# A change to a kernel

A Trainium2 kernel in Tile for eight cores. Each change is traced through the code before it is run; then its result is given, and at the end why.

## The inputs

From the reference program:

~~~python
D_MODEL = 1024
BATCH = 1
SEQ = 512
DEPTH = 2
EPS = 1e-6
D_FF = 2816
Q_BLOCK = 128
NUM_BUCKETS = 32
MAX_DISTANCE = 1024
ROPE_THETA = 10000.0
NEG_BIG = -1e30
DIFF_HEADS = 4
DIFF_QK_DIM = 32
DIFF_V_DIM = 64
DIL_HEADS = 6
DIL_HEAD_DIM = 64
DIL_PATTERNS = ((128, 1), (512, 4), (2048, 16))
MLA_HEADS = 6
MLA_Q_RANK = 256
MLA_KV_RANK = 128
MLA_NOPE_DIM = 64
MLA_ROPE_DIM = 32
MLA_V_DIM = 64
DIFF_WIDTH = DIFF_HEADS * DIFF_V_DIM
DIL_WIDTH = DIL_HEADS * DIL_HEAD_DIM
MLA_WIDTH = MLA_HEADS * MLA_V_DIM
MIX_WIDTH = DIFF_WIDTH + DIL_WIDTH + MLA_WIDTH
BIAS_HEADS = DIFF_HEADS + DIL_HEADS
IN_SIZES = (DIFF_HEADS * 2 * DIFF_QK_DIM, DIFF_HEADS * 2 * DIFF_QK_DIM, DIFF_WIDTH,
            DIL_WIDTH, DIL_WIDTH, DIL_WIDTH,
            MLA_Q_RANK, MLA_KV_RANK + MLA_ROPE_DIM)
IN_WIDTH = sum(IN_SIZES)
kernel_name = 'hybrid_parallel_diff_dilated_mla_encoder'
_drawn_inputs = setup_float32
def setup_float32(seed: int = 0) -> dict:
    key = jax.random.key(0)
    keys = iter(jax.random.split(key, 32))
    L = DEPTH
    def w(shape, fan_in):
        return jax.random.normal(next(keys), shape, jnp.float32) * fan_in ** -0.5
    def g(shape):
        return 1.0 + 0.05 * jax.random.normal(next(keys), shape, jnp.float32)
    return {
        'x': jax.random.normal(next(keys), (BATCH, SEQ, D_MODEL), jnp.float32),
        'rel_bias': 0.5 * jax.random.normal(next(keys), (NUM_BUCKETS, BIAS_HEADS), jnp.float32),
        'ffn1_norm': g((L, D_MODEL)),
        'ffn1_wg': w((L, D_MODEL, D_FF), D_MODEL),
        'ffn1_wu': w((L, D_MODEL, D_FF), D_MODEL),
        'ffn1_wd': w((L, D_FF, D_MODEL), D_FF),
        'mix_norm': g((L, D_MODEL)),
        'w_in': w((L, D_MODEL, IN_WIDTH), D_MODEL),
        'diff_q_norm': g((L, DIFF_QK_DIM)),
        'diff_k_norm': g((L, DIFF_QK_DIM)),
        'diff_lambda': 0.1 * jax.random.normal(next(keys), (L, 4, DIFF_QK_DIM), jnp.float32),
        'diff_subln': g((L, DIFF_V_DIM)),
        'dil_q_norm': g((L, DIL_HEAD_DIM)),
        'dil_k_norm': g((L, DIL_HEAD_DIM)),
        'mla_q_norm': g((L, MLA_Q_RANK)),
        'mla_q_up': w((L, MLA_Q_RANK, MLA_HEADS * (MLA_NOPE_DIM + MLA_ROPE_DIM)), MLA_Q_RANK),
        'mla_kv_norm': g((L, MLA_KV_RANK)),
        'mla_kv_up': w((L, MLA_KV_RANK, MLA_HEADS * (MLA_NOPE_DIM + MLA_V_DIM)), MLA_KV_RANK),
        'mla_qn': g((L, MLA_NOPE_DIM + MLA_ROPE_DIM)),
        'mla_kn': g((L, MLA_NOPE_DIM + MLA_ROPE_DIM)),
        'w_o': w((L, MIX_WIDTH, D_MODEL), MIX_WIDTH),
        'ffn2_norm': g((L, D_MODEL)),
        'ffn2_wg': w((L, D_MODEL, D_FF), D_MODEL),
        'ffn2_wu': w((L, D_MODEL, D_FF), D_MODEL),
        'ffn2_wd': w((L, D_FF, D_MODEL), D_FF),
    }
def setup_float32(seed=0):
    import zlib
    import numpy as np
    out = dict(_drawn_inputs(seed))
    spreads = {}
    factors = {'diff_q_norm': 2.886,
     'dil_q_norm': 8.0,
     'dil_k_norm': 8.0,
     'mla_q_norm': 8.0,
     'mla_kv_norm': 7.051,
     'mla_qn': 8.0,
     'mla_kn': 8.0}
    for name, (base, spread) in spreads.items():
        noise = np.random.default_rng([zlib.crc32(name.encode()), seed]).standard_normal(out[name].shape)
        drawn = base * np.exp(spread * noise) if base else spread * noise
        out[name] = __import__('jax').numpy.asarray(drawn.astype(out[name].dtype))
    for name, factor in factors.items():
        out[name] = (out[name] * factor).astype(out[name].dtype)
    return out
def setup_inputs():
    return {k: jnp.asarray(v).astype(jnp.bfloat16) for k, v in setup_float32(0).items()}
~~~

## The kernel

This version passes the check below. Parts that the changes do not touch are left out, as marked.

~~~python
import math
import ml_dtypes
import numpy as np
import concourse.bass as bass
import concourse.tile as tile
from concourse import mybir
from concourse.kernels.custom_comms.mesh import (
    tile_mesh_allgather_device,
    tile_mesh_alltoall_device,
)
ALL8 = ("core_a", "core_b", "hbm")
RG = [list(range(8))]
F32 = mybir.dt.float32
F16 = mybir.dt.float16
BF16 = mybir.dt.bfloat16
I32 = mybir.dt.int32
A = mybir.AluOpType
AF = mybir.ActivationFunctionType
AX = mybir.AxisListType
PSUM = bass.MemoryType.PSUM
DRAM = bass.MemoryType.DRAM
D = 1024
S = 512
T = 64
FF = 352
FROWS = (128, 128, 96)
EPS = 1e-6
NEG = -1e30
MAGIC = 1597463007.0
RC = 0.37524658
R1 = -1.25158841 / RC
R0 = 1.87634266 / RC
def input_shard_spec():
    spec = {}
    for p in ("ffn1", "ffn2"):
        spec[p + "_wg"] = (None, None, ALL8)
        spec[p + "_wu"] = (None, None, ALL8)
        spec[p + "_wd"] = (None, ALL8, None)
    return spec
def _t5_bucket(rel):
    n = np.abs(rel)
    nf = np.maximum(n, 1).astype(np.float32)
    large = 8 + (
        np.log(nf / np.float32(8)) / np.float32(math.log(1024 / 8)) * np.float32(8)
    ).astype(np.int32)
    large = np.minimum(large, 15)
    return np.where(rel > 0, 16, 0) + np.where(n < 8, n, large)
# ... lines 48 to 52 left out
    def mult(rel):
        a = np.abs(rel)
        return (
            (a <= 64).astype(int)
            + ((a % 4 == 0) & (a <= 256)).astype(int)
            + (a % 16 == 0).astype(int)
        )
# ... lines 60 to 70 left out
def _groups():
    sel = np.zeros((128, 5, 14), ml_dtypes.bfloat16)
    selt = np.zeros((14, 5, 128), ml_dtypes.bfloat16)
    for k in range(5):
        for p in range(128):
            g = 4 * k + p // 32 if k < 2 else 4 + 2 * k + p // 64
            sel[p, k, g] = 1 / 32 if k < 2 else 1 / 64
            selt[g, k, p] = 1
    return sel, selt
def kernel(tc, ins, outs):
# ... lines 81 to 96 left out
    with ExitStack() as es:
        cpool = es.enter_context(tc.tile_pool(name="const", bufs=1))
        wpool = es.enter_context(tc.tile_pool(name="w", bufs=1))
        apool = es.enter_context(tc.tile_pool(name="act", bufs=2))
        spool = es.enter_context(tc.tile_pool(name="small", bufs=2))
        psA = es.enter_context(tc.tile_pool(name="psA", bufs=5, space=PSUM))
        psS = es.enter_context(tc.tile_pool(name="psS", bufs=3, space=PSUM))
        dpool = es.enter_context(tc.tile_pool(name="dram", bufs=1, space=DRAM))
        def bank(dt=F32):
            return psA.tile([128, 512 if dt == F32 else 1024], dt, name="bank", tag="bank")
        def sbank(dt=F32):
            return psS.tile([128, 512 if dt == F32 else 1024], dt, name="sbank", tag="sbank")
# ... lines 109 to 119 left out
        SYNC = mybir.DependencyInfo(mybir.DependencyClass.Sync, mybir.DependencyReason.DATA)
        xv = ins["x"][0].rearrange("(r c t) d -> c r t d", r=8, c=2)
        xn = apool.tile([128, 4, D], BF16, name="xn", tag="kmall0", bufs=1)
        def load_x(i):
            nc.sync.dma_start(out=xn[:, i, :], in_=xv[i // 2, (i % 2) * 4 : (i % 2) * 4 + 4])
        load_x(0)
        load_x(1)
        identh = cpool.tile([128, 128], F16, name="identh")
        nc.sync.dma_start(out=identh[:], in_=idh_d[:, :])
        grow = cpool.tile([48, 128], BF16, name="grow")
        for i, n in enumerate(("ffn1_norm", "mix_norm", "ffn2_norm")):
            nc.sync.dma_start(
                out=grow[i * 16 : (i + 1) * 16, :],
                in_=ins[n][:, :].rearrange("l (a p) -> (l a) p", p=128),
            )
        hrow = cpool.tile([20, 128], BF16, name="hrow")
        nc.gpsimd.memset(hrow[:], 1.0)
        def rows(k, name, c0, n, rep):
            nc.gpsimd.dma_start(
                out=hrow[2 * k : 2 * k + 2, 0 : n * rep].rearrange("l (r n) -> l r n", r=rep),
                in_=ins[name][:, c0 : c0 + n].unsqueeze(1).broadcast_to([2, rep, n]),
            )
# ... lines 142 to 151 left out
        rg = cpool.tile([128, 2, 32], BF16, name="rg")
        lamrow = cpool.tile([128, 2, 128], BF16, name="lamrow")
        for h, n in enumerate(("mla_qn", "mla_kn")):
            nc.gpsimd.dma_start(
                out=rg[h * 64 : h * 64 + 64, :, :],
# ... lines 157 to 162 left out
        def wdma(gate, out, in_):
            i = nc.sync.dma_start(out=out, in_=in_)
            if gate is not None:
                tc.add_manual_dep(i.ins, gate.ins.name, SYNC, reason="weight load pacing")
            return i
        def load_ffn(l, p, gate, between=None):
            wg = wpool.tile([128, 8, FF], BF16, name="wg", tag="wg", bufs=2)
            wu = wpool.tile([128, 8, FF], BF16, name="wu", tag="wu", bufs=2)
            wd = wpool.tile([128, 3, D], BF16, name="wd", tag="wd", bufs=2)
            wdma(gate, wg[:], ins[p + "_wg"][l].rearrange("(a p) f -> p a f", p=128))
            if between is not None:
                between()
            wdma(gate, wu[:], ins[p + "_wu"][l].rearrange("(a p) f -> p a f", p=128))
            w = ins[p + "_wd"][l]
            wdma(gate, wd[:, 0:2, :], w[0:256, :].rearrange("(a p) f -> p a f", p=128))
            wdma(gate, wd[0:96, 2, :], w[256:352, :])
            return wg, wu, wd
        WIN_PARTS = ((256, 512), (1152, 1536), (1920, 2336), (0, 256), (768, 1152), (512, 768), (1536, 1920))
        def win_tile():
            return wpool.tile([128, 8, 2336], BF16, name="win", tag="win", bufs=1)
        def load_win(win, l, parts, gate):
            src = ins["w_in"][l].rearrange("(a p) f -> p a f", p=128)
            for i in parts:
                lo, hi = WIN_PARTS[i]
                wdma(gate, win[:, :, lo:hi], src[:, :, lo:hi])
        def load_ups(l, gate):
            qup = wpool.tile([128, 2, 576], BF16, name="qup", tag="qup", bufs=1)
            wdma(gate, qup[:], ins["mla_q_up"][l].rearrange("(a p) f -> p a f", p=128))
            kvup = wpool.tile([128, 768], BF16, name="kvup", tag="kvup", bufs=1)
            wdma(gate, kvup[:], ins["mla_kv_up"][l])
            return qup, kvup
        def wo_tile():
            return wpool.tile([128, 8, D], BF16, name="wo", tag="wo", bufs=1)
        def load_wo(wo, l, part, gate):
            w = ins["w_o"][l]
            if part == 0:
                wdma(gate, wo[:, 0:5, :], w[0:640, :].rearrange("(a p) f -> p a f", p=128))
            else:
                wdma(gate, wo[:, 5:8, :], w[640:1024, :].rearrange("(a p) f -> p a f", p=128))
        tbl = cpool.tile([33, 10], BF16, name="tbl")
        ohb = apool.tile([33, 575], BF16, name="ohb", tag="junk", bufs=1)
        def small():
            load_x(2)
            load_x(3)
            nc.vector.memset(tbl[:], NEG)
            nc.sync.dma_start(out=tbl[0:32, :], in_=ins["rel_bias"][:, :])
            nc.vector.memset(tbl[32:33, 0:4], 0.0)
            nc.sync.dma_start(out=ohb[:], in_=oh_d[bass.ds(pid, 1), :, :].rearrange("a p f -> (a p) f"))
        ffn_w = load_ffn(0, "ffn1", None, small)
        bias_a = cpool.tile([128, 4, 512], BF16, name="bias_a")
        bias_b = cpool.tile([128, 3, 512], BF16, name="bias_b")
        skew = dpool.tile([10, 575], BF16, name="skew")
        sk = skew[:]
        def skewed(h0, n, step=1):
            return bass.AP(tensor=sk.tensor, offset=sk.offset + h0 * 575, ap=[[1, T], [step * 575, n], [1, 512]])
        def bias_table():
            diag = apool.tile([10, 575], BF16, name="diag", tag="diag", bufs=1)
            ps = sbank()
            nc.tensor.matmul(ps[0:10, 0:512], tbl[:], ohb[:, 0:512], start=True, stop=True)
            nc.vector.tensor_copy(diag[:, 0:512], ps[0:10, 0:512])
            ps = sbank()
            nc.tensor.matmul(ps[0:10, 0:63], tbl[:], ohb[:, 512:575], start=True, stop=True)
            nc.vector.tensor_copy(diag[:, 512:575], ps[0:10, 0:63])
            nc.sync.dma_start(out=skew[:], in_=diag[:])
            for h in range(2):
                nc.sync.dma_start(out=bias_a[h * 64 : h * 64 + 64, :, :], in_=skewed(0, 4))
                nc.sync.dma_start(out=bias_b[h * 64 : h * 64 + 64, :, :], in_=skewed(4 + h, 3, 2))
        win = win_tile()
        load_win(win, 0, (0, 1, 2), None)
        xin = apool.tile([T, D], BF16, name="xin", tag="mxg", bufs=1)
        nc.sync.dma_start(out=xin[:], in_=ins["x"][0][bass.ds(pid * T, T), :])
        ident = cpool.tile([128, 128], F32, name="ident")
        nc.sync.dma_start(out=ident[:], in_=id_d[:, :])
        flip = cpool.tile([128, 128], BF16, name="flip")
        nc.sync.dma_start(out=flip[:], in_=flip_d[:, :])
        cs = cpool.tile([128, 32], F32, name="cs")
        nc.sync.dma_start(out=cs[:], in_=cs_d[bass.ds(pid, 1), :, :].rearrange("a p f -> (a p) f"))
        lmh = cpool.tile([128, 512], F16, name="lmh")
        nc.sync.dma_start(out=lmh[:], in_=lm_d[bass.ds(pid, 1), :, :].rearrange("a p f -> (a p) f"))
        sel5 = cpool.tile([128, 5, 14], BF16, name="sel5")
        nc.sync.dma_start(out=sel5[:], in_=sel_d[:, :, :])
        selt = cpool.tile([14, 5, 128], BF16, name="selt")
        nc.sync.dma_start(out=selt[:], in_=selt_d[:, :, :])
        load_win(win, 0, (3, 4), None)
        identb = cpool.tile([128, 128], BF16, name="identb")
        nc.vector.tensor_copy(identb[:], identh[:])
        gcol = cpool.tile([128, 48], F32, name="gcol")
# ... lines 250 to 252 left out
        onesb = cpool.tile([128, 128], BF16, name="onesb")
        nc.vector.memset(onesb[:], 1.0 / D)
        onesc = cpool.tile([128, 3], BF16, name="onesc")
        for i, n in enumerate((D, 256, 128)):
            nc.vector.memset(onesc[:, i : i + 1], 1.0 / n)
        last_w = [None]
        def rsqrt_steps(v, shape, tag):
            z = spool.tile(shape, F32, name="nz", tag=tag + "z")
            w = spool.tile(shape, F32, name="nw", tag=tag + "w")
            e = nc.vector
            last_w[0] = w
            return z, [
                lambda: e.tensor_scalar(z[:].bitcast(I32), v.bitcast(I32), -0.5, MAGIC, op0=A.mult, op1=A.add),
                lambda: e.tensor_tensor(w[:], z[:], z[:], op=A.mult),
                lambda: e.tensor_tensor(w[:], w[:], v, op=A.mult),
                lambda: e.scalar_tensor_tensor(w[:], w[:], R1, w[:], A.add, A.mult),
                lambda: e.scalar_tensor_tensor(z[:], w[:], R0, z[:], A.add, A.mult),
            ]
        def run(*chains):
            for step in range(max(len(c) for c in chains)):
                for c in chains:
                    if step < len(c):
                        c[step]()
        def rsqrt(v, shape, tag):
            z, steps = rsqrt_steps(v, shape, tag)
            run(steps)
            return z
        def mean_eps(s, scale):
            nc.vector.tensor_scalar(s, s, scale, EPS, op0=A.mult, op1=A.add)
        def norm_x1(c):
            ss4 = spool.tile([128, 2], F32, name="ss4", tag="ss4")
            xj = apool.tile([128, D], BF16, name="xj", tag="ys")
            xk = apool.tile([128, D], BF16, name="xk", tag="ys")
# ... lines 286 to 292 left out
            dr = apool.tile([128, 2, 2, 128], F16, name="dr", tag="e")
# ... lines 294 to 299 left out
        def norm_x2(c, dr):
            hall = apool.tile([128, 8, 256], F16, name="hall", tag="hall")
# ... lines 302 to 323 left out
        xT = cpool.tile([128, 8, T], F32, name="xT")
        hcol = cpool.tile([128, 20], F32, name="hcol")
        def load_xT():
            ps = bank(BF16)
            for a in range(8):
                nc.tensor.transpose(ps[:, a * T : a * T + T], xin[:, a * 128 : a * 128 + 128], identb[0:T, 0:T])
            nc.vector.tensor_copy(xT[:].rearrange("p a t -> p (a t)"), ps[:, 0:512])
            ps = sbank(BF16)
            nc.tensor.transpose(ps[:, 0:20], hrow[:], identb[0:20, 0:20])
            nc.vector.tensor_copy(hcol[:], ps[:, 0:20])
        epsr = cpool.tile([1, 192], BF16, name="epsr")
        nc.vector.memset(epsr[:, 0:128], 1.0)
        nc.vector.memset(epsr[:, 128:192], EPS)
        def H(k, l):
            return hcol[:, 2 * k + l : 2 * k + l + 1]
        def sum_parts(c, yr):
            ps = sbank()
            for r in range(8):
                i = nc.tensor.matmul(ps[:, 0:256], identh[:], yr[:, r, :], start=r == 0, stop=r == 7)
            xs = xT[:, :, c * 32 : c * 32 + 32]
            nc.vector.tensor_tensor(xs, xs, ps[:, 0:256].rearrange("p (a t) -> p a t", a=8), op=A.add)
            return i
        def sum_resid(c):
            ps = sbank()
            nc.tensor.matmul(
                ps[:, 0:256], ident[:], xT[:, :, c * 32 : c * 32 + 32], start=True, stop=False, skip_group_check=True
            )
            return ps
        def sum_more(ps, c, yr):
            for r in range(8):
                i = nc.tensor.matmul(
                    ps[:, 0:256], identh[:], yr[:, r, :], start=False, stop=r == 7, skip_group_check=True
                )
            return i, ps[:, 0:256].rearrange("p (a t) -> p a t", a=8)
        def norm_sq(c, xs=None):
            xs = xT[:, :, c * 32 : c * 32 + 32] if xs is None else xs
            sq = apool.tile([128, 8, 32], BF16, name="sq", tag="hsq")
            nc.scalar.activation(sq[:], xs, AF.Square)
            return sq
        def norm_gain(c, gi, xs=None):
            xs = xT[:, :, c * 32 : c * 32 + 32] if xs is None else xs
            xg = apool.tile([128, 8, 32], F32, name="xg", tag="hxg")
            nc.vector.tensor_tensor(
                xg[:], xs, gcol[:, gi * 8 : gi * 8 + 8].unsqueeze(2).broadcast_to([128, 8, 32]), op=A.mult,
            )
            return xg
        def norm_a(c, gi):
            sq = norm_sq(c)
            return sq, norm_gain(c, gi)
        def norm_b(sq, *between):
            ps = sbank()
            nc.tensor.matmul(ps[:, 0:32], epsr[:, 0:128], epsr[:, 128:160], start=True, stop=False)
            for a in range(8):
                nc.tensor.matmul(ps[:, 0:32], onesb[:], sq[:, a, :], start=False, stop=a == 7)
            r, steps = rsqrt_steps(ps[:, 0:32], [128, 32], "h")
            run(steps, between)
            return r[:].unsqueeze(1).broadcast_to([128, 8, 32])
        def send_h(c, sq, xg, *between):
            r = norm_b(sq, *between)
            if callable(xg):
                xg = xg()
            h = apool.tile([128, 8, 32], F16, name="h", tag="h")
            nc.vector.scalar_tensor_tensor(h[:], xg[:], RC, r, A.mult, A.mult)
            hall = apool.tile([128, 8, 256], F16, name="hall", tag="hall")
            tile_mesh_allgather_device(
                tc, hall[:], h[:].rearrange("p a t -> p (a t)"), "R p f -> S p R f", replica_groups=RG,
                stream=f"c{c}",
            )
            return hall
        def mixer_h(hl, sqx, c, gi, xs):
# ... lines 394 to 401 left out
            hf = apool.tile([128, 8, 32], F32, name="hf", tag="hf")
# ... lines 403 to 405 left out
        def mixer_hl():
            return (
                apool.tile([128, 2, 8, T], F16, name="hl", tag="hl", bufs=1),
                apool.tile([128, 8, T], BF16, name="sqx", tag="sqx", bufs=1),
            )
        def warm(n):
            ps = sbank()
            for _ in range(n):
                nc.tensor.matmul(ps[:], identh[:], lmh[:], start=True, stop=True, skip_group_check=True)
        def none():
            pass
        def ffn_chunk(w, hall, c, hooks, apart=False):
            wg, wu, wd = w
            act = apool.tile([128, 3, 256], F16, name="fact", tag="fact")
            def product(ps, m, g, W):
                for a in range(8):
                    i = nc.tensor.matmul(
                        ps[0 : FROWS[m], g * 256 : g * 256 + 256],
                        W[:, a, m * 128 : m * 128 + FROWS[m]],
                        hall[:, :, a * 32 : a * 32 + 32],
                        start=a == 0,
                        stop=a == 7,
                    )
                return i
            pss = [None] * 3
            if apart:
                pss = [bank() for m in range(3)]
                for m in range(3):
                    product(pss[m], m, 0, wg)
            for m, rows in enumerate(FROWS):
                ps = pss[m]
                if ps is None:
                    ps = bank()
                    product(ps, m, 0, wg)
                st["up"] = product(ps, m, 1, wu)
                t = apool.tile([128, 256], F32, name="ft", tag="ft", bufs=1)
                nc.scalar.activation(t[0:rows], ps[0:rows, 0:256], AF.Tanh, scale=0.5)
                v = apool.tile([128, 256], F32, name="fv", tag="fv", bufs=1)
# ... lines 444 to 448 left out
            ys = apool.tile([128, 8, 8, 32], F16, name="ys", tag="ys")
            pds = [bank() for dp in range(4)]
            def down(dp, ms):
                for dd in range(2):
                    a = dp * 2 + dd
                    for m in ms:
                        nc.tensor.matmul(
                            pds[dp][:, dd * 256 : dd * 256 + 256],
                            wd[0 : FROWS[m], m, a * 128 : a * 128 + 128],
                            act[0 : FROWS[m], m, :],
                            start=m == 0 and dd == 0,
                            stop=m == 2,
                            skip_group_check=True,
                        )
# ... lines 463 to 473 left out
            yr = apool.tile([128, 8, 256], F16, name="yr", tag="yr")
# ... lines 475 to 478 left out
        def mixer_constants():
            rope = cpool.tile([128, 2, 4, 16], F32, name="rope")
            rgf = cpool.tile([128, 2, 32], F32, name="rgf")
            nc.gpsimd.tensor_copy(rgf[:], rg[:])
            for l in range(2):
                for k, (c0, g0) in enumerate(((0, 0), (16, 16), (16, 0), (0, 16))):
                    nc.gpsimd.tensor_tensor(
                        rope[:, l, k, :], cs[:, c0 : c0 + 16], rgf[:, l, g0 : g0 + 16], op=A.mult
                    )
            qgain = cpool.tile([128, 2, 3], F32, name="qgain")
            sel = cpool.tile([128, 2, T], F16, name="sel")
            lamp = cpool.tile([128, 2, 2, 32], F32, name="lamp")
            lams = cpool.tile([128, 4], F32, name="lams")
            lamx = cpool.tile([128, 2], F32, name="lamx")
# ... lines 493 to 497 left out
            for l in range(2):
# ... lines 499 to 506 left out
                )
                for k, s in enumerate((32**-0.5, 64**-0.5, 96**-0.5)):
                    nc.vector.scalar_tensor_tensor(
                        qgain[:, l, k : k + 1], H(2 * k, l), s, H(2 * k + 1, l), A.mult, A.mult
# ... lines 511 to 514 left out
        def mixer(l, hl, sqx, win, ups, wo, sent, landed):
            qup, kvup = ups
            hi, lo = hl[:, 0], hl[:, 1]
            def columns(P, tiles, xs=(hi,)):
                for k, c0 in tiles:
                    for n, x in enumerate(xs):
                        for a in range(8):
                            nc.tensor.matmul(
                                P[:, k * T : k * T + T], win[:, a, c0 : c0 + 128], x[:, a, :],
                                start=n == 0 and a == 0, stop=n == len(xs) - 1 and a == 7,
                            )
            KT = ((0, 256), (1, 384), (2, 1152), (3, 1280), (4, 1408))
            QT = ((0, 0), (1, 128), (2, 768), (3, 896), (4, 1024))
            CT = ((0, 1920), (1, 2176), (2, 2048))
            def square(P, n, tag):
                sq = apool.tile([128, 5, T], BF16, name="sqp", tag="sqp")
                nc.scalar.activation(sq[:, 0:n, :].rearrange("p k t -> p (k t)"), P[:, 0 : n * T], AF.Square)
                return sq
            def plain(P):
                x = apool.tile([128, 320], F32, name="px", tag="dsq")
                nc.scalar.activation(x[:], P[:, 0:320], AF.Copy)
                return x
            def group_means(sq):
                ps = sbank()
                for k in range(5):
                    nc.tensor.matmul(
                        ps[0:14, 0:T], sel5[:, k, :], sq[:, k, :], start=k == 0, stop=False, skip_group_check=True
                    )
                nc.tensor.matmul(
                    ps[0:14, 0:T], epsr[:, 0:14], epsv[:], start=False, stop=True, skip_group_check=True
                )
                return ps
            def group_rsqrt(ms, tag):
                z, steps = rsqrt_steps(ms[0:14, 0:T], [14, T], tag)
                w = last_w[0]
                r = spool.tile([14, 2, T], BF16, name="nr", tag=tag + "r")
                e = nc.vector
                return r, steps[:4] + [
                    lambda: e.scalar_tensor_tensor(r[:, 0, :], w[:], R0, z[:], A.add, A.mult),
                    steps[4],
                    lambda: e.tensor_tensor(r[:, 1, :], z[:], r[:, 0, :], op=A.subtract),
                ]
            def spread(r):
                ps = sbank()
                for k in range(5):
                    for i in range(2):
                        nc.tensor.matmul(
                            ps[:, k * T : k * T + T], selt[:, k, :], r[:, i, :], start=i == 0, stop=i == 1
                        )
                return ps
            PK = bank()
            columns(PK, KT)
            sqk = square(PK, 5, "k")
            xk = plain(PK)
            PQ = bank()
            columns(PQ, QT[0:1])
            pn = sbank()
            nc.tensor.matmul(pn[0:1, 0:T], epsr[:, 0:1], epsr[:, 128:192], start=True, stop=False)
            for a in range(8):
                nc.tensor.matmul(pn[0:1, 0:T], onesc[:, 0:1], sqx[:, a, :], start=False, stop=a == 7)
            epsv = spool.tile([1, T], BF16, name="epsv", tag="epsv")
            nc.vector.tensor_scalar(epsv[:], pn[0:1, 0:T], EPS, None, op0=A.mult)
            columns(PQ, QT[1:2])
            mk = group_means(sqk)
            rk, ksteps = group_rsqrt(mk, "k")
            run(ksteps)
            columns(PQ, QT[2:5])
            sqq = square(PQ, 5, "q")
            xq = plain(PQ)
            PC = bank()
            columns(PC, CT[0:1], (hi, lo))
            mq = group_means(sqq)
            columns(PC, CT[1:2], (hi, lo))
            RK = spread(rk)
            columns(PC, CT[2:3], (hi, lo))
            kT = apool.tile([128, 5, T], F16, name="kT", tag="kT", bufs=1)
            cg = apool.tile([128, 3, T], F32, name="cg", tag="cg", bufs=1)
            chl = apool.tile([128, 2, 3, T], F16, name="chl", tag="chl", bufs=1)
            rq, qsteps = group_rsqrt(mq, "q")
            run(
                qsteps,
                [
                    none,
                    lambda: nc.vector.scalar_tensor_tensor(
                        kT[:].rearrange("p k t -> p (k t)"), xk[:], RC, RK[:, 0:320], A.mult, A.mult
                    ),
                    none,
                    lambda: nc.vector.tensor_tensor(
                        cg[:], PC[:, 0 : 3 * T].rearrange("p (k t) -> p k t", k=3),
                        hcol[:, 12 + l : 18 + l : 2].unsqueeze(2).broadcast_to([128, 3, T]), op=A.mult,
                    ),
                    lambda: nc.scalar.activation(chl[:, 0], cg[:], AF.Copy),
                    none,
                    lambda: nc.vector.tensor_tensor(chl[:, 1], cg[:], chl[:, 0], op=A.subtract),
                ],
            )
            sqc = square(PC, 3, "c")
            kall = apool.tile([128, 8, 320], F16, name="kall", tag="kall", bufs=1)
            tile_mesh_allgather_device(
                tc, kall[:], kT[:].rearrange("p k t -> p (k t)"), "R p f -> S p R f", replica_groups=RG, stream="c0"
            )
            PV = bank()
            def value_columns(d0, s0, n):
                for a in range(8):
                    for h in range(2):
                        nc.tensor.matmul(
                            PV[h * 64 : h * 64 + 64, d0 : d0 + n], hi[:, a, :],
                            win[:, a, s0 + h * n : s0 + h * n + n], start=a == 0, stop=a == 7,
                        )
            value_columns(0, 512, 128)
            value_columns(128, 1536, 192)
            RQ = spread(rq)
            pr = sbank()
            f = dict(start=False, skip_group_check=True)
            nc.tensor.matmul(pr[:, 0:1], epsr[:, 0:128], epsr[:, 128:129], start=True, stop=False, skip_group_check=True)
            for h in range(2):
                rows = slice(h * 64, h * 64 + 64)
                for a in range(8):
                    nc.tensor.matmul(pr[rows, 0:1], sqx[:, a, :], onesc[:, 0:1], stop=a == 7, **f)
                nc.tensor.matmul(pr[rows, 1:2], epsv[:], epsr[:, 0:1], stop=False, **f)
                for k in (1,) if h else (0, 2):
                    nc.tensor.matmul(
                        pr[rows, 1:2], sqc[:, k, :], onesc[:, 1 + h : 2 + h], stop=k > 0, **f
                    )
            for n, x in enumerate((hi, lo)):
                for a in range(8):
                    nc.tensor.matmul(
                        PV[64:128, 320:352], x[:, a, :], win[:, a, 2304:2336], start=n == 0 and a == 0,
                        stop=n == 1 and a == 7,
                    )
            rt, tsteps = rsqrt_steps(pr[:, 0:2], [128, 2], "t")
            tsteps.append(lambda: nc.vector.tensor_scalar(rt[:], rt[:], RC, None, op0=A.mult))
            qT = apool.tile([128, 5, T], F16, name="qT", tag="qT", bufs=1)
            def qstep(b):
                c0, c1 = ((0, 128), (128, 320))[b]
                nc.vector.scalar_tensor_tensor(
                    qT[:].rearrange("p k t -> p (k t)")[:, c0:c1], xq[:, c0:c1], qgain[:, l, b : b + 1],
                    RQ[:, c0:c1], A.mult, A.mult,
                )
            qstep(0)
            qstep(1)
            run(tsteps)
            vd = apool.tile([128, 320], F16, name="vd", tag="vd", bufs=1)
            vdi = nc.scalar.activation(vd[:], PV[:, 0:320], AF.Copy, scale=rt[:, 0:1])
            vdall = apool.tile([128, 8, 320], F16, name="vdall", tag="vdall", bufs=1)
            tile_mesh_allgather_device(
                tc, vdall[:], vd[:], "R (m p) c -> S (R p) m c", sizes=dict(m=8), replica_groups=RG, stream="c1"
            )
            sent(vdi)
            qk = apool.tile([128, 6, 96], F32, name="qk", tag="qk", bufs=1)
            def rotary_copy():
                nc.scalar.activation(
                    qk[64:128, :, 64:96], PV[64:128, 320:352].unsqueeze(1).broadcast_to([64, 6, 32]), AF.Copy,
                    scale=rt[64:128, 0:1],
                )
            vm = apool.tile([128, 6, 64], F16, name="vm", tag="vm", bufs=1)
            sqm = apool.tile([128, 6, 96], F32, name="sqm", tag="junk", bufs=1)
            s6 = spool.tile([128, 6], F32, name="s6", tag="s6")
            ra = apool.tile([128, 4, 6, 16], F32, name="ra", tag="ra", bufs=1)
            qr = apool.tile([128, 6, 32], F32, name="qr", tag="qr", bufs=1)
            pus = []
            def up(b):
                pu = bank()
                pus.append(pu)
                for k in range(2):
                    for a in range(2):
                        nc.tensor.matmul(
                            pu[0:64, 0:288], chl[:, k, 2 * a, :], qup[:, a, b * 288 : b * 288 + 288],
                            start=k == 0 and a == 0, stop=k == 1 and a == 1,
                        )
                    nc.tensor.matmul(
                        pu[64:128, 0:384], chl[:, k, 1, :], kvup[:, b * 384 : b * 384 + 384], start=k == 0, stop=k == 1
                    )
            def halves(b):
                hs = slice(b * 3, b * 3 + 3)
                return hs, pus[b][0:64, 0:288].rearrange("p (h d) -> p h d", h=3), pus[b][64:128, 0:384].rearrange(
                    "p (h d) -> p h d", h=3
                )
            def latent_copies():
                for b in range(2):
                    hs, q, kv = halves(b)
                    nc.scalar.activation(qk[0:64, hs, :], q, AF.Copy, scale=rt[0:64, 1:2])
                for b in (1, 0):
                    hs, q, kv = halves(b)
                    nc.vector.tensor_scalar(qk[64:128, hs, 0:64], kv[:, :, 0:64], rt[64:128, 1:2], None, op0=A.mult)
                for b in range(2):
                    hs = slice(b * 3, b * 3 + 3)
                    nc.scalar.activation(sqm[:, hs, :], qk[:, hs, :], AF.Square, scale=96**-0.5)
                for k in range(4):
                    x0 = 64 if k % 2 == 0 else 80
                    nc.gpsimd.tensor_tensor(
                        ra[:, k], qk[:, :, x0 : x0 + 16],
                        rope[:, l, k, :].unsqueeze(1).broadcast_to([128, 6, 16]), op=A.mult,
                    )
                nc.gpsimd.tensor_tensor(qr[:, :, 0:16], ra[:, 0], ra[:, 1], op=A.subtract)
                nc.gpsimd.tensor_tensor(qr[:, :, 16:32], ra[:, 2], ra[:, 3], op=A.add)
            r6, steps6 = rsqrt_steps(s6[:], [128, 6], "m")
            sums6 = [
                lambda hs=slice(b * 3, b * 3 + 3): nc.vector.tensor_reduce(s6[:, hs], sqm[:, hs, :], AX.X, A.add)
                for b in range(2)
            ]
            steps6 = [lambda: mean_eps(s6[:], 1.0)] + steps6
            def latent_values():
                for b in range(2):
                    hs, q, kv = halves(b)
                    nc.scalar.activation(vm[64:128, hs, :], kv[:, :, 64:128], AF.Copy, scale=rt[64:128, 1:2])
            qn = apool.tile([128, 6, 96], F32, name="qn", tag="qn", bufs=1)
            def latent_norm(b):
                for c0, c1, x in ((0, 64, qk), (64, 96, qr)):
                    hs = slice(b * 3, b * 3 + 3)
                    nc.vector.scalar_tensor_tensor(
                        qn[:, hs, c0:c1], x[:, hs, 0 : c1 - c0], RC,
                        r6[:, hs].unsqueeze(2).broadcast_to([128, 3, c1 - c0]), A.mult, A.mult,
                    )
            qm = apool.tile([96, 2, 6, 64], F16, name="qm", tag="qm", bufs=1)
            km = apool.tile([96, 2, 2, 3, 64], F16, name="km", tag="km", bufs=1)
            kmalls = [apool.tile([96, 8, 384], F16, name="kmall", tag=f"kmall{b}", bufs=1) for b in range(2)]
            vmall = apool.tile([128, 4, 384], F16, name="vmall", tag="ys")
            pms = [None, None]
            def latent_transpose(b):
                pm = bank()
                for j in range(3):
                    nc.tensor.transpose(pm[0:96, j * 128 : j * 128 + 128], qn[:, b * 3 + j, :], ident[:])
                pms[b] = pm[0:96, 0:384].rearrange("p (h c t) -> p h c t", h=3, c=2)
            def latent_keys(b):
                k = pms[b][:, :, 1, :]
                nc.scalar.activation(km[:, b, 0], k, AF.Copy)
                nc.vector.tensor_tensor(km[:, b, 1], k, km[:, b, 0], op=A.subtract)
                tile_mesh_allgather_device(
                    tc, kmalls[b][:], km[:, b].rearrange("p k h t -> p (k h t)"), "R p f -> S p R f", replica_groups=RG,
                    stream=f"c{b}",
                )
            def latent_values_send():
                tile_mesh_allgather_device(
                    tc, vmall[:], vm[64:128].rearrange("p h d -> p (h d)"), "R (m p) c -> S (R p) m c",
                    sizes=dict(m=4), replica_groups=RG, stream="c1",
                )
            def latent_queries(b):
                hs = slice(b * 3, b * 3 + 3)
                q = pms[b][:, :, 0, :]
                nc.scalar.activation(qm[:, 0, hs, :], q, AF.Copy, scale=qgain[0:96, l, 2:3])
                nc.vector.scalar_tensor_tensor(
                    qm[:, 1, hs, :], q, qgain[0:96, l, 2:3], qm[:, 0, hs, :], A.mult, A.subtract
                )
            mixT = apool.tile([128, 8, T], F16, name="mixT", tag="mixT", bufs=1)
            V_ = vdall[:].rearrange("p (h j) c -> p h j c", h=2)
            def korder(b):
                return b.rearrange("q (r j p) -> q j r p", r=8, j=4)
            def kord(k):
                return k.rearrange("d r (j p) -> d j r p", j=4)
            def scores(u):
                ps = bank()
                if u < 4:
                    h, k = u // 2, u % 2
                    nc.tensor.matmul(ps[:], flip[:], korder(bias_a[:, u, :]), start=True, stop=False)
                    for c in range(2):
                        p0 = k * 64 + c * 32
                        nc.tensor.matmul(
                            ps[c * 64 : c * 64 + 64, :], qT[p0 : p0 + 32, h, :],
                            kord(kall[p0 : p0 + 32, :, h * 64 : h * 64 + 64]),
                            start=False, stop=True, tile_position=(p0, c * 64),
                        )
                elif u < 7:
                    u -= 4
                    nc.tensor.matmul(ps[:], flip[:], korder(bias_b[:, u, :]), start=True, stop=False)
                    nc.tensor.matmul(ps[:], identb[:], korder(lmh[:]), start=False, stop=False)
                    for h in range(2):
                        p0 = h * 64
                        nc.tensor.matmul(
                            ps[p0 : p0 + 64, :], qT[p0 : p0 + 64, 2 + u, :],
                            kord(kall[p0 : p0 + 64, :, 128 + u * 64 : 192 + u * 64]),
                            start=False, stop=True, tile_position=(p0, p0),
                        )
                else:
                    u -= 7
                    for i, (a, b) in enumerate(((0, 0), (1, 0), (0, 1))):
                        for h in range(2):
                            hd = 2 * u + h
                            last = nc.tensor.matmul(
                                ps[h * 64 : h * 64 + 64, :],
                                qm[:, a, hd, :],
                                kord(kmalls[hd // 3][:, :, b * 192 + hd % 3 * 64 : b * 192 + hd % 3 * 64 + 64]),
                                start=i == 0, stop=i == 2, tile_position=(0, h * 64),
                            )
                    if u == 1:
                        landed(last)
                return ps
            def row_max(ps):
                nm = spool.tile([128, 1], F32, name="nm", tag="nm")
                nc.vector.tensor_reduce(nm[:], ps[:], AX.X, A.max, negate=True)
                tick(2)
                return nm
            def expo(ps, nm):
                e = apool.tile([128, 512], F16, name="e", tag="e", bufs=2)
                sm = spool.tile([128, 1], F32, name="sm", tag="sm")
                nc.scalar.activation(e[:], ps[:], AF.Exp, bias=nm[:], accum_out=sm[:])
                return e, sm
            def inverse(u, sm):
                rs = spool.tile([128, 1], F32, name="rs", tag="rs")
                nc.vector.reciprocal(rs[:], sm[:])
                tick()
                n = 64 if u < 4 else 128
                dg = apool.tile([128, 128], F16, name="dg", tag="dg", bufs=2)
                nc.vector.tensor_scalar(
                    dg[:, 0:n], sel[:, l, :] if u < 4 else identh[:], rs[:], None, op0=A.mult
                )
                tick()
                return dg, n
            def transposed(u, e, dg, n):
                pt = bank()
                for j in range(4):
                    nc.tensor.matmul(
                        pt[:, j * n : j * n + n], e[:, j * 128 : j * 128 + 128], dg[:, 0:n], start=True, stop=True
                    )
                eT = apool.tile([128, 4, 128], F16, name="eT", tag="eT", bufs=2)
                nc.scalar.activation(eT[:, :, 0:n], pt[:, 0 : 4 * n].rearrange("p (j q) -> p j q", j=4), AF.Copy)
                return eT
            pd = sbank()
            py = sbank()
            def project(k):
                for a in range(8):
                    nc.tensor.matmul(
                        py[:, a * 64 : a * 64 + 64], wo[:, k, a * 128 : a * 128 + 128], mixT[:, k, :],
                        start=False, stop=k == 7, skip_group_check=True,
                    )
            def values(u, eT):
                if u < 4:
                    h, k = u // 2, u % 2
                    for j in range(4):
                        nc.tensor.matmul(
                            pd[0:64, u * 64 : u * 64 + 64], eT[:, j, 0:64], V_[:, h, j, k * 64 : k * 64 + 64],
                            start=j == 0, stop=j == 3,
                        )
                    return
                k = u - 2
                po = sbank()
                for j in range(4):
                    for h in range(2):
                        if u < 7:
                            hd = 2 * (u - 4) + h
                            v = V_[:, hd // 3, j, 128 + (hd % 3) * 64 : 192 + (hd % 3) * 64]
                        else:
                            v = vmall[:, j, (u - 7) * 128 + h * 64 : (u - 7) * 128 + h * 64 + 64]
                        nc.tensor.matmul(
                            po[h * 64 : h * 64 + 64, 0:64], v, eT[:, j, h * 64 : h * 64 + 64],
                            start=j == 0, stop=j == 3, tile_position=(0, h * 64),
                        )
                nc.vector.tensor_copy(mixT[:, k, :], po[:, 0:64])
                tick()
            later = []
            def tick(n=1):
                for _ in range(min(n, len(later))):
                    later.pop(0)()
            dn = apool.tile([64, 4, 64], F16, name="dn", tag="dn", bufs=1)
            def diff_norm():
                sq = apool.tile([64, 256], F32, name="dsq2", tag="dsq2", bufs=1)
                nc.scalar.activation(sq[:], pd[0:64, 0:256], AF.Square, scale=0.125)
                s4 = spool.tile([64, 4], F32, name="s4d", tag="s4d")
                r4, steps = rsqrt_steps(s4[:], [64, 4], "o")
                later.append(
                    lambda: nc.vector.tensor_reduce(s4[:], sq[:].rearrange("p (h d) -> p h d", h=4), AX.X, A.add)
                )
                later.append(lambda: mean_eps(s4[:], 1.0))
                later.extend(steps)
                later.append(
                    lambda: nc.vector.scalar_tensor_tensor(
                        dn[:], pd[0:64, 0:256].rearrange("p (h d) -> p h d", h=4), RC,
                        r4[:].unsqueeze(2).broadcast_to([64, 4, 64]), A.mult, A.mult,
                    )
                )
            def diff_out():
                tick(len(later))
                pdt = sbank(F16)
                for h in range(2):
                    nc.tensor.transpose(
                        pdt[:, h * 64 : h * 64 + 64],
                        dn[:, 2 * h : 2 * h + 2, :].rearrange("p a d -> p (a d)"),
                        identh[0:64, 0:64],
                    )
                nc.vector.tensor_scalar(
                    mixT[:, 0:2, :].rearrange("p a t -> p (a t)"), pdt[:, 0:128], H(9, l), None, op0=A.mult
                )
            pss, nms, ex = {}, {}, {}
            def start(u):
                pss[u] = scores(u)
                nms[u] = row_max(pss[u])
            start(0)
            start(1)
            ex[0] = expo(pss[0], nms[0])
            rotary_copy()
            up(0)
            up(1)
            nc.tensor.matmul(
                py[:], ident[:], xT[:].rearrange("p a t -> p (a t)"), start=True, stop=False, skip_group_check=True
            )
            latent_copies()
            prev = None
            for u in range(10):
                if u < 9:
                    ex[u + 1] = expo(pss[u + 1], nms[u + 1])
                if u in (2, 3):
                    latent_keys(u - 2)
                dg, n = inverse(u, ex[u][1])
                if u == 0:
                    later.extend(sums6 + steps6)
                    tick(2)
                if u < 8:
                    start(u + 2)
                if u < 3:
                    warm(2)
                if u == 1:
                    tick(len(later))
                    latent_norm(0)
                eT = transposed(u, ex[u][0], dg, n)
                if u == 1:
                    latent_transpose(0)
                    latent_norm(1)
                    latent_values()
                    latent_values_send()
                if u == 2:
                    latent_transpose(1)
                if u in (3, 4):
                    latent_queries(u - 3)
                if prev is not None:
                    values(*prev)
                if u == 4:
                    diff_norm()
                if u == 7:
                    diff_out()
                    project(2)
                    project(3)
                if u == 8:
                    project(0)
                    project(1)
                    project(4)
                if u == 9:
                    project(5)
                    project(6)
                prev = (u, eT)
            values(*prev)
            project(7)
            return py
        def finish(c):
            yo = apool.tile([32, D], BF16, name="yo", tag=("kall", "vdall")[c], bufs=1)
            for b in range(2):
                ps = bank()
                for a in range(4):
                    nc.tensor.transpose(
                        ps[0:32, a * 128 : a * 128 + 128], xT[:, b * 4 + a, c * 32 : c * 32 + 32], ident[:]
                    )
                if b == 0:
                    nc.vector.tensor_copy(yo[:, 0:512], ps[0:32, :])
                else:
                    nc.scalar.activation(yo[:, 512:1024], ps[0:32, :], AF.Copy)
            yall = apool.tile([128, 2, D], BF16, name="yall", tag="hall")
            tile_mesh_allgather_device(
                tc, yall[:], yo[:], "R (m p) c -> S (R p) m c", sizes=dict(m=2), replica_groups=RG, stream=f"c{c}"
            )
            ov = out[0].rearrange("(r c m p) d -> c m r p d", r=8, c=2, m=2)
            for m in range(2):
                nc.sync.dma_start(out=ov[c, m], in_=yall[:, m, :])
        got = {}
        def sent(l):
            return lambda gate: load_wo(wo, l, 0, gate)
        def landed(l):
            def f(gate):
                load_wo(wo, l, 1, gate)
                got[l] = load_ffn(l, "ffn2", gate)
            return f
        def mixer_to_ffn(l, py):
            pv = py[:].rearrange("p (a t) -> p a t", a=8)
            xs = [pv[:, :, c * 32 : c * 32 + 32] for c in range(2)]
            xg = []
            sq = [norm_sq(0, xs[0])]
            xg.append(norm_gain(0, 4 + l, xs[0]))
            sq.append(norm_sq(1, xs[1]))
            halls = [send_h(0, sq[0], xg[0])]
            halls.append(send_h(1, sq[1], lambda: xg[1], lambda: xg.append(norm_gain(1, 4 + l, xs[1]))))
            nc.scalar.activation(xT[:].rearrange("p a t -> p (a t)"), py[:], AF.Copy)
            warm(8)
            return halls
        dr0 = norm_x1(0)
        halls = [norm_x2(0, dr0)]
        dr1 = norm_x1(1)
        def first_b():
            halls.append(norm_x2(1, dr1))
        def first_c():
            load_xT()
            bias_table()
        ya = ffn_chunk(ffn_w, halls[0], 0, {2: first_b, 3: first_c}, apart=True)
        rope, qgain, sel = mixer_constants()
        hl, sqx = mixer_hl()
        def sum_a():
            st["gate"] = sum_parts(0, ya)
        def to_mixer(gi):
            return lambda: mixer_h(hl, sqx, 0, gi, None)
        yb = ffn_chunk(ffn_w, halls[1], 1, {1: sum_a, 2: to_mixer(2)})
        def last_sum(l):
            ps = sum_resid(1)
            warm(8)
            gate, xs = sum_more(ps, 1, yb)
            warm(2)
            mixer_h(hl, sqx, 1, 2 + l, xs)
            return gate
        gate = last_sum(0)
        load_win(win, 0, (5, 6), gate)
        ups = load_ups(0, gate)
        wo = wo_tile()
        py = mixer(0, hl, sqx, win, ups, wo, sent(0), landed(0))
        halls = mixer_to_ffn(0, py)
        w2 = got[0]
        nxt = []
        win = win_tile()
        def loads_a():
            st["w"] = load_ffn(1, "ffn1", st["up"])
        def sum_a2():
            st["gate"] = sum_parts(0, ya)
            st["n"] = norm_a(0, 1)
            load_win(win, 1, (0, 1), st["gate"])
        def send_a():
            nxt.append(send_h(0, *st["n"]))
        ya = ffn_chunk(w2, halls[0], 0, {0: loads_a})
        yb = ffn_chunk(w2, halls[1], 1, {1: sum_a2, 2: send_a})
        ffn_w = st["w"]
        def sum_b2():
            st["gate"] = sum_parts(1, yb)
            st["n"] = norm_a(1, 1)
        def send_b():
            load_win(win, 1, (2,), st["up"])
            nxt.append(send_h(1, *st["n"]))
        def loads_b():
            load_win(win, 1, (3, 4), st["up"])
        ya = ffn_chunk(ffn_w, nxt[0], 0, {0: sum_b2, 1: send_b, 2: loads_b})
        hl, sqx = mixer_hl()
        def sum_a3():
            gate = sum_parts(0, ya)
            load_win(win, 1, (5, 6), gate)
        yb = ffn_chunk(ffn_w, nxt[1], 1, {1: sum_a3, 2: to_mixer(3)})
        gate = last_sum(1)
        ups = load_ups(1, gate)
        wo = wo_tile()
        py = mixer(1, hl, sqx, win, ups, wo, sent(1), landed(1))
        halls = mixer_to_ffn(1, py)
        def last_a():
            sum_parts(0, ya)
# ... lines 1060 to 1064 left out
~~~

## The check

Each version is built for the chip and then run in the instruction-level simulator with its race detector on. The run must end, and the outputs must be finite and agree with the reference within bounds. A version can fail by a data race, a semaphore race, a deadlock, NaN or inf, wrong values, a read of memory that it has not written, or a refusal by the build. The simulator fills memory that was never written with NaN and refuses most reads of bytes that still belong to an earlier tile. Tile gives a tile its slot at its first write; tiles of one tag take their slots in the order in which the code first writes them, while other ready work may be reordered; a deadlock over slots is found when the kernel is built.

## Change 1, to the kernel above

~~~diff
--- before.py
+++ after.py
@@ -636,12 +636,6 @@
                     nc.tensor.matmul(
                         pr[rows, 1:2], sqc[:, k, :], onesc[:, 1 + h : 2 + h], stop=k > 0, **f
                     )
-            for n, x in enumerate((hi, lo)):
-                for a in range(8):
-                    nc.tensor.matmul(
-                        PV[64:128, 320:352], x[:, a, :], win[:, a, 2304:2336], start=n == 0 and a == 0,
-                        stop=n == 1 and a == 7,
-                    )
             rt, tsteps = rsqrt_steps(pr[:, 0:2], [128, 2], "t")
             tsteps.append(lambda: nc.vector.tensor_scalar(rt[:], rt[:], RC, None, op0=A.mult))
             qT = apool.tile([128, 5, T], F16, name="qT", tag="qT", bufs=1)
@@ -663,6 +657,12 @@
             sent(vdi)
             qk = apool.tile([128, 6, 96], F32, name="qk", tag="qk", bufs=1)
             def rotary_copy():
+                for n, x in enumerate((hi, lo)):
+                    for a in range(8):
+                        nc.tensor.matmul(
+                            PV[64:128, 320:352], x[:, a, :], win[:, a, 2304:2336], start=n == 0 and a == 0,
+                            stop=n == 1 and a == 7,
+                        )
                 nc.scalar.activation(
                     qk[64:128, :, 64:96], PV[64:128, 320:352].unsqueeze(1).broadcast_to([64, 6, 32]), AF.Copy,
                     scale=rt[64:128, 0:1],
@@ -912,27 +912,33 @@
             for u in range(10):
                 if u < 9:
                     ex[u + 1] = expo(pss[u + 1], nms[u + 1])
-                if u in (2, 3):
-                    latent_keys(u - 2)
+                if u == 1:
+                    latent_values()
                 dg, n = inverse(u, ex[u][1])
                 if u == 0:
                     later.extend(sums6 + steps6)
                     tick(2)
-                if u < 8:
+                if u == 2:
+                    nms[4] = row_max(pss[4])
+                    latent_keys(0)
+                    latent_keys(1)
+                elif u < 8:
                     start(u + 2)
-                if u < 3:
+                if u < 2:
                     warm(2)
+                eT = transposed(u, ex[u][0], dg, n)
                 if u == 1:
                     tick(len(later))
                     latent_norm(0)
-                eT = transposed(u, ex[u][0], dg, n)
-                if u == 1:
+                    latent_norm(1)
+                    values(*prev)
+                    prev = None
+                    pss[4] = scores(4)
+                    warm(3)
                     latent_transpose(0)
-                    latent_norm(1)
-                    latent_values()
+                    latent_transpose(1)
+                if u == 2:
                     latent_values_send()
-                if u == 2:
-                    latent_transpose(1)
                 if u in (3, 4):
                     latent_queries(u - 3)
                 if prev is not None:
~~~

### Trace

1. The diff, in order.
 - Hunk 1 removes 16 matmuls into `PV[64:128, 320:352]` (tag `bank`).
 - Hunk 2 puts the same 16 at the head of `rotary_copy`, before the copy into `qk[64:128, :, 64:96]`.
 - Hunk 3 reshapes the loop over `u`. `latent_values()` moves ahead of `inverse(1)`, and `scores(4)` moves to u=1 with its `row_max` at u=2. Both `latent_norm` and both `latent_transpose` calls come in u=1, and `values(0)` moves earlier in u=1. Both `latent_keys` come in u=2, with `latent_values_send()` after them. The `warm` counts change. Tags touched include `bank` (5), `sbank` (3), `nm`, `eT`, `vm`, `km`, `kmall0`, `kmall1`, `ys`, and streams c0 and c1.

2. Rotary matmuls: are the operands still alive? They read `hi`, `lo` and `win[:, a, 2304:2336]`. The `win` and `hl` tags have bufs=1, and their next tiles are written only after `mixer` returns. A release depends on all accessors, so the later read only delays it. `n`, `x` and `a` are local loop names in the function. `PV` is still the bank of this layer, and `rotary_copy()` is called once, after `start(1)` and `expo(0)`.

3. Does `start=n == 0 and a == 0` now harm finished columns of `PV`? The Trainium skill's PSUM page says a first matmul clears written bits over the bank in the written quadrants, not data. Columns 0:320 are complete: both `value_columns` calls were issued earlier on TensorE, and no later matmul adds to them. The reader `vdi = nc.scalar.activation(vd[:], PV[:, 0:320], ...)` now precedes the matmuls in the code. That makes TensorE against ScalarE on one bank, and Tile serializes two engines on one bank of a tensor. The copy in `rotary_copy` reads 320:352 after the 16th matmul as an ordinary read-after-write. No unordered pair remains here.

4. Bank slots: can the longer lives of the `pm` tiles and `s4` close a cycle? Write order after PV is s0, s1, up0, up1, s2, pt0, s3, pt1, s4, pm0, pm1, pt2, s5, pt3, s6. Each line counts tiles whose last reader comes later in the code.
 - up0: PV's last reader is `rotary_copy`, already issued; s0 went with `expo(0)`. s1 is live, so 2 with up0, then 3 with up1.
 - s2: up0, up1, s2 = 3 (s1 read by `expo(1)`); pt0 makes 4.
 - s3 at u=1: `expo(2)` has read s2, and `latent_copies` and the moved `latent_values` have read up0 and up1. Live: 1; pt1 makes 2.
 - s4: pt1 was read by the `eT` copy; live s3, s4.
 - pm0, pm1: s3, s4, pm0, pm1 = 4.
 - pt2 at u=2: `expo(3)` has read s3; s4, pm0, pm1, pt2 = 4.
 - s5 at u=3: `expo(4)` has read s4; pm0, pm1, s5 = 3; pt3 makes 4. `latent_queries(0)` then ends pm0.
 - s6 at u=4: s5 has been read; pm1, s6, then pt4 = 3; `latent_queries(1)` ends pm1.
 The peak is 4 of 5, and every release needed comes from an earlier line, so this tag gives no slot cycle.

5. `sbank`: three slots, with `pd` and `py` long-lived. `py` is first written before `latent_copies`. `warm(2)` at u=0 and u=1 each take a slot with matmuls only. `pd` is first written by `values(0)` in u=1, followed by `warm(3)`. RQ and `pr` were consumed by `qstep` and `tsteps` before the loop. At most py, pd and one other are live; later `po` and `pdt` use that third slot one after another.

6. Is any score index skipped or doubled? u=0 starts 2, u=1 starts 3 and also runs `scores(4)`. u=2 takes the `if` branch with `row_max(pss[4])`, so `start(4)` is not called. u=3 to 7 start 5 to 9. `expo(4)` is called at u=3, after `nms[4]` exists. `nm` has two slots: nm4 takes nm2's, whose reader `expo(2)` ran in u=1. `scores(4)` needs `bias_b`, `lmh`, `qT` and `kall`, all written before the loop.

7. `values`: is the prior pair lost? At u=1 `values(*prev)` uses (0, eT0), then `prev = None` skips the tail call, then `prev = (1, eT1)`. At u=2 the tail runs `values(1)`, and so on; the last call after the loop is u=9. All ten run once. `eT` has two slots: eT2 needs eT0, read in u=1. `diff_norm` at u=4 follows `values(3)`, which is issued in that same trip, so all four columns of `pd` are there.

8. The `later` list: is `r6` finished before `latent_norm(0)`? Eight items enter at u=0: two sums, `mean_eps`, five rsqrt steps. `tick(2)` takes 2 and `row_max` takes 2. At u=1 `inverse` takes 2 and `row_max(s3)` takes 2, reaching 8. `tick(len(later))` is then a no-op on an empty list. Both norms fill `qn` for heads 0..2 and 3..5, and the transposes read `qn` after both. The reduce of `sqm` follows both Square activations.

9. Values and keys: `latent_values` reads `pus[b]` and `rt`, both written before the loop, and fills `vm[64:128]`. `latent_values_send` at u=2 reads it later. `latent_keys(0)` and `(1)` at u=2 read `pms[0]` and `pms[1]`, set at u=1, and write `km[:, b, 0]` then `km[:, b, 1]`. ScalarE and VectorE share the pm bank, and Tile orders them. `qm` for heads 0–2 comes at u=3 and 3–5 at u=4; `scores(7)` is issued at u=5, `scores(8)` at u=6 and `scores(9)` at u=7. `vmall` is sent at u=2 and first used in `values(7)`.

10. Collectives: c1 carried vdall, vmall, kmall1 and now carries vdall, kmall1, vmall; c0 keeps kall, kmall0. Could cores disagree on order? The loop is straight Python with no core-dependent branch, so all eight issue alike. The c1 source tiles `vd`, `km` and `vm` are distinct, `kmall0`/`kmall1` are separate tags, and `vmall` still comes before the next `ys` tile. The library's body is not printed; nothing printed makes its use depend on the old c1 order.

11. Weighing: slot counts peak at 4 of 5 and 3 of 3, every operand is written under its name before its first read, and no index is lost. Left-out lines hold none of the moved code. The riskiest new access is the late write to `PV[64:128, 320:352]` while `vd` reads the bank; the Tile dependency from `vdi` closes it. The reordered c1 stream leaves a small doubt. A pass is the forecast.

Verdict before the run: it passes the check (chance of passing: 87 in 100).

### Result

The version passed the check.

## Why change 1 passed

A near version deadlocked:

~~~text
concourse.bass_interp.DeadlockException: Deadlock detected!
Tile bank_1139 (needed by I-1140, InstMatmult from kernel.py::826) is waiting for a slot of tag 'bank' (without tag= or offset=, a tile's tag is its name) of pool 'psA' (bufs=5); all of that tag's slots are held by bank_1008, bank_1015, bank_1097, bank_1106, bank_1110.
If the tiles on a line above must be live at the same time, raise bufs= for their tag or give some of them another tag.
Core 0, ins I-1141, InstMatmult from kernel.py::826 deadlocked waiting for instruction I-1140, InstMatmult from kernel.py::826 to start in instruction I-1141
[cut]
~~~

From that version to this one:

~~~diff
--- before.py
+++ after.py
@@ -637,10 +637,4 @@
                         pr[rows, 1:2], sqc[:, k, :], onesc[:, 1 + h : 2 + h], stop=k > 0, **f
                     )
-            for n, x in enumerate((hi, lo)):
-                for a in range(8):
-                    nc.tensor.matmul(
-                        PV[64:128, 320:352], x[:, a, :], win[:, a, 2304:2336], start=n == 0 and a == 0,
-                        stop=n == 1 and a == 7,
-                    )
             rt, tsteps = rsqrt_steps(pr[:, 0:2], [128, 2], "t")
             tsteps.append(lambda: nc.vector.tensor_scalar(rt[:], rt[:], RC, None, op0=A.mult))
@@ -664,4 +658,10 @@
             qk = apool.tile([128, 6, 96], F32, name="qk", tag="qk", bufs=1)
             def rotary_copy():
+                for n, x in enumerate((hi, lo)):
+                    for a in range(8):
+                        nc.tensor.matmul(
+                            PV[64:128, 320:352], x[:, a, :], win[:, a, 2304:2336], start=n == 0 and a == 0,
+                            stop=n == 1 and a == 7,
+                        )
                 nc.scalar.activation(
                     qk[64:128, :, 64:96], PV[64:128, 320:352].unsqueeze(1).broadcast_to([64, 6, 32]), AF.Copy,
@@ -913,4 +913,6 @@
                 if u < 9:
                     ex[u + 1] = expo(pss[u + 1], nms[u + 1])
+                if u == 1:
+                    latent_values()
                 dg, n = inverse(u, ex[u][1])
                 if u == 0:
@@ -937,5 +939,4 @@
                     latent_transpose(1)
                 if u == 2:
-                    latent_values()
                     latent_values_send()
                 if u in (3, 4):
~~~

The place that decides is the `bank` tag (`bufs=5`) when u=2 calls `transposed`, whose `pt = bank()` needs a slot. Live then are `pss[4]`, which `scores(4)` writes at u=1 and `expo(4)` reads only at u=3, and the two `latent_transpose` tiles. `latent_keys` reads those at u=2, but `latent_queries` reads them last, at u=3 and u=4. That is three, and `pt` makes four. The fifth slot is spare because `latent_values()` runs at the head of u=1 and is the last reader of both `pus` tiles, after `latent_copies()`.

In the near version `latent_values()` stood at u=2, after `transposed(2)`. Both `pus` tiles were then still held: two `pus`, `pss[4]` and two `pms` make five, and `pt` is a sixth. The message agrees: `bank_1139`, needed by I-1140, waits while bank_1008, bank_1015, bank_1097, bank_1106 and bank_1110 hold every slot. The message does not name their variables, but the numbers fit the two `pus`, `pss[4]` and the two `pms`, in that order, if tiles and instructions share one count. From 1008 to 1015 is one tile and the six matmuls of `up(0)`. From 1097 to 1106 is `scores(4)` with its four matmuls, then the tile and three matmuls of `warm(3)`. From 1106 to 1110 is one tile and three transposes.

The rule, from the message and the setting: a tile whose tag has no free slot waits for a release, and here the release came from a reader placed later. Moving the rotary matmuls does not change this count, since `PV` lives until `rotary_copy` either way; that move alone is not run.

On a chip. No chip run of this version is shown, and a pass in the simulator leaves that open.

The trace in hindsight. The forecast was right. Step 4 decided it: it lists the tiles live at pt2 as "s4, pm0, pm1, pt2 = 4" and credits the moved `latent_values` with ending up0 and up1. A recount gives the same, with a peak of 4 of 5; without that move the count is 6. Step 11 calls the late `PV` write the riskiest access, whereas the near run failed at pt2's slot, which step 4 had already closed for this version. The doubt about the reordered c1 stream in step 10, whose library body is not printed, is settled for the simulator only. No step rested on left-out kernel lines.

To carry over. When a change makes PSUM tiles start earlier within a fixed set of slots, recount the live tiles at every new tile's first write, and check that the last readers of enough older tiles to leave it a slot stand before that write in the code.
